# A change to a kernel

A Trainium2 kernel in Tile for eight cores. Each change is traced through the code before it is run; then its result is given, and at the end why.

## The inputs

From the reference program:

~~~python
D_MODEL = 2048
BATCH = 1
SEQ = 512
DEPTH = 1
D_MIX = D_MODEL
CHUNK = 128
SGU_GROUPS = 8
SGU_DIM = (D_MIX // 2) // SGU_GROUPS
SGU_WIDTH = SGU_GROUPS * SGU_DIM
HEAD_DIM = 64
N_Q_HEADS = (D_MIX // 2) // HEAD_DIM
N_KV_HEADS = 2
WINDOW = 128
ATTN_WIDTH = N_Q_HEADS * HEAD_DIM
KV_WIDTH = N_KV_HEADS * HEAD_DIM
IN_WIDTH = 2 * SGU_WIDTH + ATTN_WIDTH + 2 * KV_WIDTH
PEER_HEADS = 8
N_KEYS = 128
N_EXPERTS = N_KEYS * N_KEYS
PEER_TOPK = 16
D_QUERY = 256
EXPERT_BLOCK = 128
EPS = 1e-6
kernel_name = "hybrid_gmlp_swa_sink_peer_block"
_first_inputs = setup_float32
_narrow_inputs = setup_float32
_drawn_inputs = setup_float32
def setup_float32(seed: int = 0) -> dict:
    key = jax.random.key(0)
    ks = jax.random.split(key, 16)
    L = DEPTH
    def nrm(k, shape, scale):
        return jax.random.normal(k, shape, jnp.float32) * scale
    return {
        "x": nrm(ks[0], (BATCH, SEQ, D_MODEL), 1.0),
        "norm1_g": 1.0 + nrm(ks[1], (L, D_MODEL), 0.01),
        "w_in": nrm(ks[2], (L, D_MODEL, IN_WIDTH), D_MODEL ** -0.5),
        "sgu_ln_g": 1.0 + nrm(ks[3], (L, SGU_GROUPS, SGU_DIM), 0.01),
        "sgu_ln_b": nrm(ks[4], (L, SGU_GROUPS, SGU_DIM), 0.01),
        "w_spatial": nrm(ks[5], (L, SGU_GROUPS, CHUNK, CHUNK), CHUNK ** -0.5),
        "b_spatial": 1.0 + nrm(ks[6], (L, SGU_GROUPS, CHUNK), 0.01),
        "attn_sinks": nrm(ks[7], (L, N_Q_HEADS), 0.5),
        "w_out": nrm(ks[8], (L, D_MIX, D_MODEL), D_MIX ** -0.5),
        "norm2_g": 1.0 + nrm(ks[9], (L, D_MODEL), 0.01),
        "w_query": nrm(ks[10], (L, D_MODEL, PEER_HEADS * D_QUERY), D_MODEL ** -0.5),
        "sub_keys": nrm(ks[11], (L, 2, N_KEYS, D_QUERY // 2), (D_QUERY // 2) ** -0.5),
        "expert_down": nrm(ks[12], (L, N_EXPERTS, D_MODEL), D_MODEL ** -0.5),
        "expert_up": nrm(ks[13], (L, N_EXPERTS, D_MODEL), PEER_HEADS ** -0.5),
        "norm_f_g": 1.0 + nrm(ks[14], (D_MODEL,), 0.01),
    }
def setup_float32(seed=0):
    import zlib
    import numpy as np
    out = dict(_first_inputs(seed))
    spreads = {}
    factors = {}
    for name, (base, spread) in spreads.items():
        noise = np.random.default_rng([zlib.crc32(name.encode()), seed]).standard_normal(out[name].shape)
        drawn = base * np.exp(spread * noise) if base else spread * noise
        out[name] = __import__('jax').numpy.asarray(drawn.astype(out[name].dtype))
    for name, factor in factors.items():
        out[name] = (out[name] * factor).astype(out[name].dtype)
    return out
def setup_float32(seed=0):
    out = dict(_narrow_inputs(seed))
    wider = {'norm1_g': 4.32,
     'sgu_ln_g': 7.29,
     'sgu_ln_b': 7.58,
     'b_spatial': 5.83,
     'attn_sinks': 11.51,
     'norm2_g': 3.79,
     'norm_f_g': 6.27}
    for name, times in wider.items():
        mean = out[name].mean()
        out[name] = (mean + times * (out[name] - mean)).astype(out[name].dtype)
    return out
def setup_float32(seed=0):
    import zlib
    import numpy as np
    out = dict(_drawn_inputs(seed))
    spreads = {}
    factors = {}
    for name, (base, spread) in spreads.items():
        noise = np.random.default_rng([zlib.crc32(name.encode()), seed]).standard_normal(out[name].shape)
        drawn = base * np.exp(spread * noise) if base else spread * noise
        out[name] = __import__('jax').numpy.asarray(drawn.astype(out[name].dtype))
    for name, factor in factors.items():
        out[name] = (out[name] * factor).astype(out[name].dtype)
    return out
def setup_inputs():
    return {k: jnp.asarray(v).astype(jnp.bfloat16) for k, v in setup_float32(0).items()}
~~~

## The kernel

This version passes the check below. Parts that the changes do not touch are left out, as marked.

~~~python
from contextlib import ExitStack
import concourse.bass as bass
import concourse.tile as tile
from concourse import mybir
BF = mybir.dt.bfloat16
F32 = mybir.dt.float32
U32 = mybir.dt.uint32
ALU = mybir.AluOpType
ACTF = mybir.ActivationFunctionType
AX = mybir.AxisListType
ALL = ("core_a", "core_b", "hbm")
GROUPS = [list(range(8))]
EPS = 1e-6
NEG = -1e30
MARK = -3e38
ON_PE = (0, 1)
def input_shard_spec():
    return {
        "sgu_ln_g": (None, ALL, None),
        "sgu_ln_b": (None, ALL, None),
        "w_spatial": (None, ALL, None, None),
        "b_spatial": (None, ALL, None),
# ... lines 23 to 29 left out
def kernel(tc, ins, outs):
# ... lines 31 to 40 left out
    with es:
# ... lines 42 to 44 left out
        P = es.enter_context(tc.sbuf_pool(name="persist", bufs=1))
        PS = es.enter_context(tc.psum_pool(name="ps", bufs=1))
        def pg(shape=(128, 512), dt=F32, name="pg"):
            return PS.tile(list(shape), dt, name=name, tag="g", bufs=4)
        def pt(shape=(128, 1024), dt=BF, name="pt"):
            return PS.tile(list(shape), dt, name=name, tag="t", bufs=2)
        def pd(shape=(128, 1024), dt=BF, name="pd"):
            return PS.tile(list(shape), dt, name=name, tag="d", bufs=2)
        ident = P.tile([128, 128], BF, name="ident")
        blk1 = P.tile([128, 128], BF, name="blk1")
        half = P.tile([128, 1], F32, name="half")
        dT = [P.tile([128, 16, 128], BF, name=f"dT{i}") for i in range(16)]
        h2T = P.tile([128, 2, 8, 2, 256], BF, name="h2T")
        x2 = P.tile([128, 4, 256], BF, name="x2")
        gf = P.tile([128, 256], BF, name="gf")
        skT = P.tile([128, 2, 128], BF, name="skT")
        qTr = P.tile([128, 2, 512], BF, name="qTr")
        rbc2 = P.tile([128, 512], BF, name="rbc2")
        xt = P.tile([128, 4, 256], BF, name="xt")
        xr = P.tile([128, 2, 512], BF, name="xr")
        p1 = ExitStack()
        A = p1.enter_context(tc.sbuf_pool(name="p1", bufs=1))
        gsm = A.tile([16, 128], BF, name="gsm")
        wsp = A.tile([128, 128], BF, name="wsp")
        g2s = A.tile([1, 256], BF, name="g2s")
        bsp = A.tile([1, 128], BF, name="bsp")
        snk = A.tile([128, 2], BF, name="snk")
        lng = A.tile([128, 2, 128], BF, name="lng")
        sk = A.tile([128, 2, 128], BF, name="sk")
        wo = A.tile([128, 16, 256], BF, name="wo")
        xo = A.tile([128, 4, 256], BF, name="xo")
        wq = A.tile([128, 16, 256], BF, name="wq")
        dns = []
        def load_dn():
            i = len(dns)
            if 3 <= i < 5:
                dn = dflat[i + 11]
            else:
                dn = P.tile([128, 2048], BF, name="dn", tag="dn", bufs=3)[:]
            src = down_d[128 * i:128 * (i + 1), :]
            if i in ON_PE:
                nc.sync.dma_start(out=dn, in_=src)
            else:
                for e in range(4):
                    nc.sync.dma_start(out=dn[:, 512 * e:512 * (e + 1)],
                                      in_=src[32 * e:32 * (e + 1)].rearrange("a (g c) -> g a c", g=4))
            dns.append(dn)
        def dp_pe(i, hf):
            tp = pt(name="dp")
            v = dns[i].rearrange("e (p k) -> e k p", k=16)
            for k in range(8):
                nc.tensor.transpose(tp[:, 128 * k:128 * (k + 1)], v[:, 8 * hf + k], ident[:])
            return i, hf, tp
        def dp_ev(st, eng="a"):
            i, hf, tp = st
            dst = dT[i][:, 8 * hf:8 * hf + 8, :].rearrange("p k e -> p (k e)")
            if eng == "a":
                nc.scalar.copy(dst, tp[:])
            else:
                nc.vector.tensor_copy(dst, tp[:])
        def dpv(i, hf):
            v = dns[i].rearrange("p (e b k) -> p k e b", e=4, k=16)
            nc.vector.transpose(dT[i][:, 8 * hf:8 * hf + 8, :].rearrange("p k (e a) -> p k e a", e=4),
                                v[:, 8 * hf:8 * hf + 8])
        onef = A.tile([128, 128], F32, name="onef")
        oneb = A.tile([128, 128], BF, name="oneb")
        identf = A.tile([128, 128], F32, name="identf")
        mask = A.tile([128, 2, 256], BF, name="mask")
        kz = [A.tile([128, 512], BF, name=f"kz{h}") for h in range(2)]
        io_p = A.tile([128, 128], mybir.dt.int32, name="io_p")
        io_f = A.tile([128, 128], F32, name="io_f")
        g1T = A.tile([128, 16], F32, name="g1T")
        ss = A.tile([128, 4], F32, name="ss")
        rstd = A.tile([128, 4], F32, name="rstd")
        dg = A.tile([128, 4, 128], BF, name="dg")
        rbc1 = A.tile([128, 512], F32, name="rbc1")
        g2T = A.tile([128, 2], F32, name="g2T")
        wspT = A.tile([128, 128], BF, name="wspT")
        snf = A.tile([128, 2], F32, name="snf")
        vk = A.tile([128, 4, 192], BF, name="vk")
        vg = A.tile([128, 4, 128], BF, name="vg")
        qT = A.tile([128, 512], BF, name="qT")
        ut = A.tile([128, 512], BF, name="ut")
        uT = A.tile([128, 512], BF, name="uT")
        mx = A.tile([128, 2, 2, 2], F32, name="mx")
        nmx = A.tile([128, 2, 2, 2], F32, name="nmx")
        esk = A.tile([128, 2, 2, 2], F32, name="esk")
        den = A.tile([128, 2, 2, 2], F32, name="den")
        bst = A.tile([128, 4, 6], F32, name="bst")
        mv = A.tile([128, 4, 2], F32, name="mv")
        rs = A.tile([128, 4], F32, name="rs")
        vn = A.tile([128, 4, 128], BF, name="vn")
        aT = A.tile([128, 512], BF, name="aT")
        at = A.tile([128, 512], BF, name="at")
        gT = A.tile([128, 1], F32, name="gT")
        Cb = A.tile([128, 128], F32, name="Cb")
        rstd8 = A.tile([128, 4], F32, name="rstd8")
        nrstd8 = A.tile([128, 4], F32, name="nrstd8")
# ... lines 143 to 148 left out
        xT = A0.tile([128, 16, 512], BF, name="xT")
        w_v = w_in.rearrange("(k p) c -> p k c", p=128)
        nc.scalar.dma_start(out=gsm[:], in_=ins["norm1_g"][0].rearrange("(k p) -> k p", p=128))
        def load_x(T):
            nc.sync.dma_start(out=xs[T], in_=x[128 * T:128 * (T + 1), :])
        def load_w(c, part):
            ks = slice(4 * c, 4 * c + 4)
            for o, n, src in (((256, 128, pid * 128 + 2048), (384, 64, (pid // 4) * 64 + 3072), (448, 64, (pid // 4) * 64 + 3200)),
                              ((0, 128, pid * 128), (128, 128, pid * 128 + 1024)))[part]:
                nc.sync.dma_start(out=wi[c][:, :, o:o + n], in_=w_v[:, ks, bass.ds(src, n)])
        load_x(0)
        load_x(1)
        load_w(0, 0)
        load_w(1, 0)
        load_x(2)
        load_x(3)
        load_w(0, 1)
        load_w(2, 0)
        load_w(3, 0)
        for c in (1, 2, 3):
            load_w(c, 1)
        nc.sync.dma_start(out=lng[:, 0, :], in_=ins["sgu_ln_g"][0].to_broadcast([128, 128]))
        nc.sync.dma_start(out=lng[:, 1, :], in_=ins["sgu_ln_b"][0].to_broadcast([128, 128]))
        nc.sync.dma_start(out=sk[:], in_=ins["sub_keys"][0].rearrange("s k d -> k s d"))
        nc.sync.dma_start(out=wo[:], in_=w_out.rearrange("(k p) n -> p k n", p=128))
        nc.sync.dma_start(out=xo[:], in_=x[:, bass.ds(pid * 256, 256)].rearrange("(t p) n -> p t n", p=128))
        load_dn()
        nc.sync.dma_start(out=wq[:], in_=wq_d.rearrange("(p k) c -> p k c", k=16))
        def load_more():
            after(bT[0:1, 256:264])
            load_dn()
            after(aT[0:1, 256:264])
            load_dn()
            after(h2l[0][0:1, 1, 0:8])
            load_dn()
            after(h2l[1][0:1, 1, 0:8])
            for _ in range(4):
                load_dn()
        zero = A.tile([128, 512], BF, name="zero")
        nc.vector.memset(zero[:], 0.0)
        nc.gpsimd.memset(ident[:], 1.0)
        nc.gpsimd.affine_select(out=ident[:], in_=ident[:], compare_op=ALU.is_equal, fill=0.0,
                                base=0, pattern=[[-1, 128]], channel_multiplier=1)
        nc.gpsimd.dma_start(out=wsp[:], in_=ins["w_spatial"][0, 0])
        nc.gpsimd.dma_start(out=g2s[:], in_=ins["norm2_g"][:])
        nc.gpsimd.dma_start(out=bsp[:], in_=ins["b_spatial"][0])
        nc.gpsimd.dma_start(out=snk[:], in_=ins["attn_sinks"][:].to_broadcast([128, 2]))
        nc.gpsimd.memset(onef[:], 1.0)
        nc.gpsimd.memset(half[:], -0.5)
        nc.gpsimd.memset(oneb[:], 1.0)
        nc.gpsimd.affine_select(out=identf[:], in_=onef[:], compare_op=ALU.is_equal, fill=0.0,
                                base=0, pattern=[[-1, 128]], channel_multiplier=1)
        nc.gpsimd.memset(mask[:], 0.0)
        nc.gpsimd.memset(mask[:, 0, 0:128], NEG)
        nc.gpsimd.affine_select(out=mask[:, 1, 0:128], in_=mask[:, 1, 0:128], compare_op=ALU.is_ge, fill=NEG,
                                base=-1, pattern=[[1, 128]], channel_multiplier=-1)
# ... lines 205 to 213 left out
        def rsqrt(dst, src, scale):
            nc.gpsimd.tensor_scalar(out=dst, in0=src, scalar1=scale, scalar2=EPS, op0=ALU.mult, op1=ALU.add)
            nc.gpsimd.tensor_tensor(out=dst, in0=dst, in1=half[:, 0:1].to_broadcast([128, dst.shape[-1]]), op=ALU.pow)
        def keep_warm(n, warm=None):
            if warm is None:
                warm = pd((128, 512), F32, name="warm")
            for _ in range(n):
                nc.tensor.matmul(warm[:], zero[:, 0:128], zero[:], start=True, stop=True)
        keep_warm(10)
        smp = pt(name="smp")
        nc.tensor.transpose(smp[:, 0:16], gsm[:], ident[0:16, 0:16])
        nc.vector.tensor_copy(g1T[:], smp[:, 0:16])
        aTf = [A0.tile([128, 8, 256], BF, name=f"aTf{p}") for p in range(2)]
        bTf = [A0.tile([128, 8, 256], BF, name=f"bTf{p}") for p in range(2)]
        sq8 = [A0.tile([8, 256], BF, name=f"sq8{p}") for p in range(2)]
# ... lines 229 to 231 left out
        bT = A0.tile([128, 512], BF, name="bT")
        scr = A0.tile([1, 8], BF, name="scr")
        def after(ap):
            nc.sync.dma_start(out=scr[:], in_=ap)
        def xpose(T):
            for hf in range(2):
                tp = pt() if hf == 0 else pd()
                for k in range(8):
                    kk = hf * 8 + k
                    nc.tensor.transpose(tp[:, 128 * k:128 * (k + 1)], xs[T][:, 128 * kk:128 * (kk + 1)], ident[:])
                dst = xT[:, hf * 8:hf * 8 + 8, 128 * T:128 * (T + 1)]
                src = tp[:].rearrange("p (k t) -> p k t", k=8)
                if hf == 0:
                    nc.vector.tensor_copy(dst, src)
                else:
                    nc.scalar.copy(dst, src)
        def sumsq(T, c0=0):
            nc.scalar.activation(out=junk[:, c0:], in_=xs[T][:, c0:], func=ACTF.Square, accum_out=ss[:, T:T + 1])
        def gain(c, part, eng=nc.vector):
            for k in range(4):
                w = wi[c][:, k, 0:256] if part else wi[c][:, k, 256:512]
                eng.tensor_scalar(out=w, in0=w, scalar1=g1T[:, 4 * c + k:4 * c + k + 1], scalar2=1.0, op0=ALU.mult, op1=ALU.mult)
        za = [pg((128, 2, 256), name=f"za{p}") for p in range(2)]
        zb = [pg((128, 2, 256), name=f"zb{p}") for p in range(2)]
        def proj(c, p, part):
            cs = slice(256 * p, 256 * p + 256)
            acc = (za, zb)[part][p]
            for k in range(4):
                kk = 4 * c + k
                w = wi[c][:, k, :]
                nc.tensor.matmul(acc[:, 0, :], w[:, 0:128] if part else w[:, 256:384], xT[:, kk, cs],
                                 start=(kk == 0), stop=False)
                for b in range(2):
                    T = 2 * p + b
                    nc.tensor.matmul(acc[:, 1, 128 * b:128 * b + 128], xT[:, kk, 128 * T:128 * (T + 1)],
                                     w[:, 128:256] if part else w[:, 384:512], start=False, stop=(kk == 15 and b == 1))
        def rstds(p):
            h = slice(2 * p, 2 * p + 2)
            rsqrt(rstd[:, h], ss[:, h], 1.0 / 2048)
            nc.gpsimd.tensor_scalar(out=rstd8[:, h], in0=rstd[:, h], scalar1=0.125, scalar2=0.0, op0=ALU.mult, op1=ALU.add)
            nc.gpsimd.tensor_scalar(out=nrstd8[:, h], in0=rstd[:, h], scalar1=-0.125, scalar2=0.0, op0=ALU.mult, op1=ALU.add)
        def rstd_row():
            for T in range(4):
                nc.vector.tensor_scalar(out=dg[:, T, :], in0=ident[:], scalar1=rstd[:, T:T + 1], scalar2=None, op0=ALU.mult)
            rbp = pt((128, 512), F32, name="rbp")
            nc.tensor.matmul(rbp[:], oneb[:], dg[:].rearrange("p a b -> p (a b)"), start=True, stop=True)
            nc.scalar.copy(rbc1[:], rbp[:])
        dum = A.tile([128, 1], F32, name="dum")
        xpose(0)
# ... lines 281 to 284 left out
        gain(0, 0)
        proj(0, 0, 0)
        gain(1, 0)
        proj(1, 0, 0)
        xpose(2)
        xpose(3)
        gain(0, 1, nc.gpsimd)
        sumsq(2)
        sumsq(3)
        nc.scalar.activation(out=dum[:], in_=half[:], func=ACTF.Exp)
        rstds(1)
        for c in (1, 2, 3):
            gain(c, 1, nc.gpsimd)
        proj(0, 1, 0)
        proj(1, 1, 0)
        gain(2, 0)
        proj(2, 0, 0)
        proj(2, 1, 0)
        gain(3, 0)
        proj(3, 0, 0)
        proj(3, 1, 0)
        def params():
            nc.vector.tensor_copy(g2T[:], smq[:, 0:4:2])
            nc.vector.tensor_copy(gT[:], smq[:, 4:5])
            nc.vector.tensor_copy(wspT[:], smq[:, 128:256])
            nc.vector.tensor_copy(skT[:].rearrange("p a b -> p (a b)"), smq[:, 256:512])
        def z_keys(p):
            for b in range(2):
                T = 2 * p + b
                nc.vector.tensor_scalar(out=vk[:, T, 64:192].rearrange("p (r c) -> p r c", r=2),
                                        in0=za[p][:, 1, 128 * b:128 * b + 64].unsqueeze(1).to_broadcast([128, 2, 64]),
                                        scalar1=rstd[:, T:T + 1], scalar2=None, op0=ALU.mult)
        def z_query(p):
            cs = slice(256 * p, 256 * p + 256)
            nc.scalar.copy(qT[:, cs], za[p][:, 0, :])
        def z_values(p):
            for b in range(2):
                T = 2 * p + b
                nc.scalar.activation(out=vk[:, T, 0:64], in_=za[p][:, 1, 128 * b + 64:128 * b + 128], func=ACTF.Copy,
                                     scale=rstd[:, T:T + 1])
        def z_ut(p):
            cs = slice(256 * p, 256 * p + 256)
            nc.vector.tensor_tensor(out=ut[:, cs], in0=zb[p][:, 0, :], in1=rbc1[:, cs], op=ALU.mult)
        def z_gelu(p):
            cs = slice(256 * p, 256 * p + 256)
            for b in range(2):
                T = 2 * p + b
                nc.scalar.activation(out=vg[:, T, :], in_=zb[p][:, 1, 128 * b:128 * b + 128], func=ACTF.Gelu,
                                     scale=rstd[:, T:T + 1])
            nc.scalar.activation(out=uT[:, cs], in_=ut[:, cs], func=ACTF.Gelu)
        def ln_stats(p):
            for T in (2 * p, 2 * p + 1):
                nc.vector.bn_stats(out=bst[:, T, :], in_=vg[:, T, :])
                nc.vector.bn_aggr(out=mv[:, T, :], in_=bst[:, T, :])
            rsqrt(rs[:, 2 * p:2 * p + 2], mv[:, 2 * p:2 * p + 2, 1], 1.0)
        def ln_apply(p):
            for T in (2 * p, 2 * p + 1):
                nc.vector.tensor_scalar(out=vn[:, T, :], in0=vg[:, T, :], scalar1=mv[:, T, 0:1], scalar2=rs[:, T:T + 1],
                                        op0=ALU.subtract, op1=ALU.mult)
        def keys(p):
            cs = slice(256 * p, 256 * p + 256)
            tk = pt((128, 256), name="tk")
            for b in range(2):
                nc.tensor.transpose(tk[:, 128 * b:128 * (b + 1)], vk[:, 2 * p + b, 64:192], ident[:])
            nc.vector.tensor_copy(kz[0][0:64, cs], tk[0:64, :])
            nc.vector.tensor_copy(kz[1][64:128, cs], tk[64:128, :])
        scs = {}
        def scores(p):
            for h in range(2):
                sc = scs[p, h] = (pg if p else pd)((128, 2, 256), F32, name="sc")
                mk = mask[:] if p == 0 else mask[:, 1, :].unsqueeze(1).to_broadcast([128, 2, 256])
                nc.tensor.matmul(sc[:], ident[:], mk, start=True, stop=False)
                for b in range(2):
                    T = 2 * p + b
                    lo = 128 if T == 0 else 0
                    nc.tensor.matmul(sc[:, b, lo:256], qT[:, 128 * T:128 * (T + 1)],
                                     kz[h][:, 128 * T - 128 + lo:128 * T + 128], start=False, stop=(b == 1))
        def maxes(p):
            for h in range(2):
                nc.vector.tensor_reduce(out=mx[:, p, h, :], in_=scs[p, h][:], axis=AX.X, op=ALU.max)
            for b in range(2):
                T = 2 * p + b
                nc.vector.scalar_tensor_tensor(out=nmx[:, p, :, b], in0=mx[:, p, :, b], scalar=nrstd8[:, T:T + 1],
                                               in1=snf[:], op0=ALU.mult, op1=ALU.min)
            nc.vector.tensor_tensor(out=esk[:, p], in0=nmx[:, p], in1=snf[:].unsqueeze(2).to_broadcast([128, 2, 2]),
                                    op=ALU.subtract)
        pb = [A.tile([128, 2, 2, 256], BF, name=f"pb{p}") for p in range(2)]
        def exps(p):
            for h in range(2):
                for b in range(2):
                    T = 2 * p + b
                    nc.scalar.activation(out=pb[p][:, h, b, :], in_=scs[p, h][:, b, :], func=ACTF.Exp,
                                         scale=rstd8[:, T:T + 1], bias=nmx[:, p, h, b:b + 1],
                                         accum_out=den[:, p, h, b:b + 1])
                if h == 0:
                    nc.scalar.activation(out=esk[:, p], in_=esk[:, p], func=ACTF.Exp)
        sps = {}
        def gated_mix(p):
            sp = sps[p] = pt((128, 256), F32, name="sp")
            for b in range(2):
                nc.tensor.matmul(sp[:, 128 * b:128 * (b + 1)], vn[:, 2 * p + b, :], wspT[:], start=(b == 0), stop=(b == 1))
        def gated_out(p):
            cs = slice(256 * p, 256 * p + 256)
            nc.vector.scalar_tensor_tensor(out=at[:, cs].rearrange("p (b t) -> p b t", b=2),
                                           in0=sps[p][:].rearrange("p (b t) -> p b t", b=2), scalar=gT[:],
                                           in1=Cb[:].unsqueeze(1).to_broadcast([128, 2, 128]), op0=ALU.mult, op1=ALU.add)
        def gated_mul(p):
            cs = slice(256 * p, 256 * p + 256)
            nc.vector.tensor_tensor(out=aT[:, cs], in0=at[:, cs], in1=uT[:, cs], op=ALU.mult)
        def gated_send(p):
            ia = cc.remote_dma_broadcast_einops(aTf[p][:], aT[:, 256 * p:256 * p + 256], remote_sem=cc.sems[p],
                                                repeat="R p x -> S p R x")
            cc.wait_inc(cc.sems[p], ia, acquire=[aTf[p][:]])
        tpps, pTs, obs = {}, {}, {}
        def norm_add(p, h):
            nc.vector.tensor_tensor(out=den[:, p, h], in0=den[:, p, h], in1=esk[:, p, h], op=ALU.add)
        def norm_rec(p, h):
            nc.vector.reciprocal(den[:, p, h], den[:, p, h])
        def att_norm(p, h):
            if h == 0:
                tpps[p] = pt((128, 2, 2, 2, 128), name="tpp")
            for b in range(2):
                nc.vector.tensor_scalar(out=pb[p][:, h, b, :], in0=pb[p][:, h, b, :], scalar1=den[:, p, h, b:b + 1],
                                        scalar2=None, op0=ALU.mult)
                for s in range(2):
                    nc.tensor.transpose(tpps[p][:, h, b, s, :], pb[p][:, h, b, 128 * s:128 * (s + 1)], ident[:])
        def att_evac(p, h):
            pT = pTs[p, h] = A.tile([128, 2, 2, 128], BF, name="pT", tag="pT", bufs=4)
            if h == 1:
                nc.scalar.copy(pT[:], tpps[p][:, h])
            else:
                nc.vector.tensor_copy(pT[:], tpps[p][:, h])
        def att_out(p, h):
            if h == 0:
                obs[p] = pt((128, 256), F32, name="ob")
            for b in range(2):
                T = 2 * p + b
                ss_ = [1] if T == 0 else [0, 1]
                for s in ss_:
                    nc.tensor.matmul(obs[p][64 * h:64 * h + 64, 128 * b:128 * (b + 1)], vk[:, T - 1 + s, 0:64],
                                     pTs[p, h][:, b, s, :], start=(s == ss_[0]), stop=(s == 1))
        def att_send(p):
            cs = slice(256 * p, 256 * (p + 1))
            nc.vector.tensor_copy(bT[:, cs], obs[p][:])
            ib = cc.remote_dma_broadcast_einops(bTf[p][:], bT[:, cs], remote_sem=cc.sems[2 + p], repeat="R p x -> S p R x")
            cc.wait_inc(cc.sems[2 + p], ib, acquire=[bTf[p][:]])
        h2l = [A0.tile([128, 2, 256], BF, name=f"h2l{p}") for p in range(2)]
        x2q = [A0.tile([128, 2, 256], BF, name=f"x2q{p}") for p in range(2)]
        ssr = [A0.tile([1, 256], BF, name=f"ssr{p}") for p in range(2)]
        xps = []
        def x_start(p, warm=0):
            xps.append([(pg if p else pd)((128, 256), F32, name="xp") for _ in range(2)])
            for _ in range(warm):
                for d in range(2):
                    nc.tensor.matmul(xps[p][d][:], zero[:, 0:128], zero[:, 0:256], start=True, stop=True)
            for d in range(2):
                for b in range(2):
                    nc.tensor.matmul(xps[p][d][:, 128 * b:128 * (b + 1)], xo[:, 2 * p + b, d:256:2], ident[:],
                                     start=(b == 0), stop=False)
        def x_part(p, z, d, last=False):
            for k in range(8):
                nc.tensor.matmul(xps[p][d][:], wo[:, 8 * z + k, d:256:2], (aTf, bTf)[z][p][:, k, :],
                                 start=False, stop=(last and k == 7))
        def x_evac(p):
            cs = slice(256 * p, 256 * (p + 1))
            nc.vector.tensor_scalar(out=h2l[p][:, 0, :], in0=xps[p][0][:], scalar1=g2T[:, 0:1], scalar2=None, op0=ALU.mult)
            nc.scalar.activation(out=h2l[p][:, 1, :], in_=xps[p][1][:], func=ACTF.Copy, scale=g2T[:, 1:2])
            ih = cc.remote_dma_broadcast_einops(h2T[:, p].rearrange("p c d x -> p (c d x)"),
                                                h2l[p][:].rearrange("p d x -> p (d x)"),
                                                remote_sem=cc.sems[4 + p], repeat="R (i c) x -> S (R i) (c x)",
                                                sizes=dict(i=16, c=8))
            cc.wait_inc(cc.sems[4 + p], ih, acquire=[h2T[:, p]])
            for d in range(2):
                nc.scalar.activation(out=x2q[p][:, d, :], in_=xps[p][d][:], func=ACTF.Square)
            for d in range(2):
                nc.scalar.copy(xr[:, d, cs], xps[p][d][:])
        def x_sq(p):
            ssp = pt((1, 256), F32, name="ssp")
            for d in range(2):
                nc.tensor.matmul(ssp[:], oneb[:, 0:1], x2q[p][:, d, :], start=(d == 0), stop=(d == 1))
            nc.vector.tensor_copy(ssr[p][:], ssp[:])
            isq = cc.remote_dma_broadcast_einops(sq8[p][:], ssr[p][:], remote_sem=cc.sems[6 + p], repeat="R p x -> S (R p) x")
            cc.wait_inc(cc.sems[6 + p], isq, acquire=[sq8[p][:]])
        def x_trans(T):
            xtp = pt((128, 256), name="xtp")
            for d in range(2):
                nc.tensor.transpose(xtp[:, 128 * d:128 * (d + 1)], xr[:, d, 128 * T:128 * (T + 1)], ident[:])
            nc.scalar.copy(xt[:, T, :].rearrange("p (m d) -> p d m", d=2), xtp[:].rearrange("p (d m) -> p d m", d=2))
        qps = []
        def q_part(p, k0, k1):
            if k0 == 0:
                qps.append(pg((128, 2, 256), name="qp"))
            for kk in range(k0, k1):
                for s in range(2):
                    nc.tensor.matmul(qps[p][:, s, :], wq[:, kk, 128 * s:128 * (s + 1)], h2T[:, p, kk // 2, kk % 2, :],
                                     start=(kk == 0 and s == 0), stop=(kk == 15 and s == 1))
        r2c = [A0.tile([128, 2], F32, name=f"r2c{p}") for p in range(2)]
        dg2 = [A0.tile([128, 2, 128], BF, name=f"dg2{p}") for p in range(2)]
        epsa = A0.tile([128, 1], F32, name="epsa")
        nc.gpsimd.memset(epsa[:], EPS)
        def r2_col(p):
            r2p = pt((128, 2), F32, name="r2p")
            for b in range(2):
                nc.tensor.matmul(r2p[:, b:b + 1], sq8[p][:, 128 * b:128 * (b + 1)], oneb[0:8, 0:1], start=True, stop=True)
            nc.scalar.activation(out=r2c[p][:], in_=r2p[:], func=ACTF.Sqrt, scale=1.0 / 2048, bias=epsa[:])
            nc.vector.reciprocal(r2c[p][:], r2c[p][:])
            for b in range(2):
                nc.vector.tensor_scalar(out=dg2[p][:, b, :], in0=ident[:], scalar1=r2c[p][:, b:b + 1], scalar2=None, op0=ALU.mult)
        def r2_row(p):
            rb2 = pt((128, 256), F32, name="rb2")
            nc.tensor.matmul(rb2[:], oneb[:], dg2[p][:].rearrange("p a b -> p (a b)"), start=True, stop=True)
            nc.scalar.copy(rbc2[:, 256 * p:256 * p + 256], rb2[:])
        def q_evac(p):
            cs = slice(256 * p, 256 * p + 256)
            nc.vector.tensor_tensor(out=qTr[:, :, cs], in0=qps[p][:], in1=rbc2[:, cs].unsqueeze(1).to_broadcast([128, 2, 256]),
                                    op=ALU.mult)
        def h2_scale(p, c0=0, c1=8):
            for c in range(c0, c1):
                nc.vector.tensor_tensor(out=h2T[:, p, c], in0=h2T[:, p, c], op=ALU.mult,
                                        in1=rbc2[:, 256 * p:256 * p + 256].unsqueeze(1).to_broadcast([128, 2, 256]))
        nc.vector.tensor_scalar(out=snf[:], in0=snk[:], scalar1=-1.0, scalar2=None, op0=ALU.mult)
        z_keys(0)
        z_query(0)
        z_values(0)
        keys(0)
        z_keys(1)
        z_query(1)
        z_values(1)
        proj(0, 0, 1)
        keys(1)
        scores(0)
        maxes(0)
        exps(0)
        proj(0, 1, 1)
        scores(1)
        maxes(1)
        exps(1)
        for h in range(2):
            norm_add(0, h)
        for h in range(2):
            norm_rec(0, h)
        proj(1, 0, 1)
        proj(1, 1, 1)
        proj(2, 0, 1)
        att_norm(0, 0)
        att_norm(0, 1)
        proj(3, 0, 1)
        att_evac(0, 0)
        att_evac(0, 1)
        nc.scalar.activation(out=dum[:], in_=half[:], func=ACTF.Gelu)
        rstd_row()
        att_out(0, 0)
        att_out(0, 1)
        proj(2, 1, 1)
        for h in range(2):
            norm_add(1, h)
        for h in range(2):
            norm_rec(1, h)
        att_send(0)
        att_norm(1, 0)
        att_norm(1, 1)
        z_ut(0)
        z_gelu(0)
        smq = pt(name="smq")
        for d in range(2):
            nc.tensor.transpose(smq[:, 2 * d:2 * d + 1], g2s[:].rearrange("o (p d) -> o d p", d=2)[:, d], ident[0:1, 0:1])
        nc.tensor.transpose(smq[:, 4:5], lng[0:1, 0, :], ident[0:1, 0:1])
        nc.tensor.transpose(smq[:, 128:256], wsp[:], ident[:])
        nc.tensor.transpose(smq[:, 256:384], sk[:, 0, :], ident[:])
        nc.tensor.transpose(smq[:, 384:512], sk[:, 1, :], ident[:])
        proj(3, 1, 1)
        att_evac(1, 0)
        att_evac(1, 1)
        att_out(1, 0)
        att_out(1, 1)
        ln_stats(0)
        att_send(1)
        z_ut(1)
        z_gelu(1)
        params()
        cps = pt((128, 128), F32, name="cps")
        nc.tensor.matmul(cps[:], lng[:, 1, :], wspT[:], start=True, stop=False)
        nc.tensor.matmul(cps[:], oneb[0:1, :], bsp[:], start=False, stop=True)
        x_start(0)
        d00 = dp_pe(0, 0)
        ln_apply(0)
        nc.vector.tensor_copy(Cb[:], cps[:])
        gated_mix(0)
        dp_ev(d00)
        ln_stats(1)
        gated_out(0)
        gated_mul(0)
        gated_send(0)
        x_part(0, 1, 0)
        x_part(0, 1, 1)
        ln_apply(1)
        gated_mix(1)
        gated_out(1)
        gated_mul(1)
        gated_send(1)
        x_start(1)
        x_part(1, 1, 0)
        x_part(0, 0, 0, True)
        x_part(0, 0, 1, True)
        x_evac(0)
        x_part(1, 1, 1)
        x_sq(0)
        d01 = dp_pe(0, 1)
        dp_ev(d01)
        nc.vector.tensor_scalar(out=io_p[:], in0=io_p[:], scalar1=15, scalar2=None, op0=ALU.bitwise_and)
        nc.vector.tensor_copy(io_f[:], io_p[:])
        nc.vector.tensor_scalar(out=blk1[:], in0=io_f[:], scalar1=0.0, scalar2=None, op0=ALU.is_equal)
        x_part(1, 0, 0, True)
        x_part(1, 0, 1, True)
        x_evac(1)
        load_more()
        d10 = dp_pe(1, 0)
        x_sq(1)
        dp_ev(d10)
        dpv(2, 0)
        d11 = dp_pe(1, 1)
        r2_col(0)
        dp_ev(d11)
        q_part(0, 0, 8)
        r2_row(0)
        dpv(2, 1)
        q_part(0, 8, 16)
        q_evac(0)
        r2_col(1)
        h2_scale(0)
        q_part(1, 0, 8)
        r2_row(1)
        dpv(3, 0)
        q_part(1, 8, 16)
        q_evac(1)
        dpv(3, 1)
        dpv(4, 0)
        dpv(4, 1)
        C1.close()
        order.close()
        nc.gpsimd.dma_start(out=gf[:], in_=gfl)
        p0.close()
        p1.close()
        B = es.enter_context(tc.sbuf_pool(name="p2", bufs=1))
        gat = B.tile([128, 4, 16, 128], BF, name="gat")
        io_j = B.tile([128, 128], F32, name="io_j")
        iota = B.tile([128, 128, 8], BF, name="iota")
        nc.gpsimd.iota(io_j[:], pattern=[[1, 128]], base=0, channel_multiplier=0, allow_small_or_imprecise_dtypes=True)
        nc.gpsimd.tensor_copy(iota[:], io_j[:].unsqueeze(2).to_broadcast([128, 128, 8]))
        io16_ = B.tile([128, 16], BF, name="io16")
        nc.gpsimd.tensor_copy(io16_[:], io_j[:, 0:16])
        io16 = io16_[:]
        rcv = [B.tile([16, 8, 48], BF, name=f"rcv{q}") for q in range(4)]
        Gr = [B.tile([128, 8, 16, 16], BF, name=f"Gr{q}") for q in range(4)]
        C2 = ExitStack()
        cc = C2.enter_context(tc.collective(replica_groups=GROUPS, sems=9,
                                            shared_outs=[x2[:]] + [t[:] for t in rcv] + [t[:] for t in Gr]))
        rc3s, IJWs, ohs, Gss = {}, {}, {}, {}
        def route_c(q):
            rc3 = rc3s[q] = B.tile([16, 3, 8, 16], BF, name="rc3", tag="rc3", bufs=2)
            nc.vector.tensor_copy(rc3[:], rcv[q][:].rearrange("t r (c k) -> t c r k", c=3))
        def route_p(*qs):
            for q in qs:
                ptr = pt((128, 3, 16), name="ptr")
                for c in range(3):
                    nc.tensor.transpose(ptr[:, c, :], rc3s[q][:, c].rearrange("t r k -> t (r k)"), ident[0:16, 0:16])
                IJW = IJWs[q] = B.tile([128, 3, 16], BF, name="IJW", tag="IJW", bufs=4)
                nc.scalar.copy(IJW[:], ptr[:])
        def route_o(q, tb):
            IJW = IJWs[q]
            oA = B.tile([128, 128, 8], BF, name="oA", tag="oA", bufs=2)
            oB = B.tile([128, 128, 8], BF, name="oB", tag="oB", bufs=2)
            ohs[q, tb] = oA, oB
            def bc(c):
                return IJW[:, c, 8 * tb:8 * tb + 8].unsqueeze(1).to_broadcast([128, 128, 8])
            nc.vector.tensor_tensor(out=oA[:], in0=iota[:], in1=bc(0), op=ALU.is_equal)
            nc.vector.tensor_tensor(out=oB[:], in0=iota[:], in1=bc(1), op=ALU.is_equal)
            nc.vector.tensor_tensor(out=oA[:], in0=oA[:], in1=bc(2), op=ALU.mult)
        def route_g(q, tb):
            if tb == 0:
                Gss[q] = B.tile([128, 8, 16, 16], BF, name="Gs", tag="Gs", bufs=2)
            Gs = Gss[q]
            oA, oB = ohs[q, tb]
            for t4 in range(2):
                gp = pt((128, 512), F32, name="gp")
                for u in range(4):
                    nc.tensor.matmul(gp[:, 128 * u:128 * (u + 1)], oB[:, :, 4 * t4 + u], oA[:, :, 4 * t4 + u],
                                     start=True, stop=True)
                t0 = 8 * tb + 4 * t4
                nc.scalar.copy(Gs[:, :, :, t0:t0 + 4].rearrange("p s i t -> p t (s i)"),
# ... lines 675 to 681 left out
        ssb = B.tile([128, 4, 256], F32, name="ssb")
        def route_s(*qs):
            for q in qs:
                rsp = pt((128, 256), F32, name="rsp")
                for s in range(2):
                    nc.tensor.matmul(rsp[:, 128 * s:128 * (s + 1)], qTr[:, s, 128 * q:128 * (q + 1)], skT[:, s, :],
                                     start=True, stop=True)
                nc.scalar.copy(ssb[:, q, :], rsp[:])
        def down_tile(i, dp, mid={}):
            for kk in range(16):
                if kk in mid:
                    mid[kk]()
                nc.tensor.matmul(dp[:], dT[i][:, kk, :], h2T[:, :, kk // 2, kk % 2, :], start=(kk == 0), stop=(kk == 15))
        dp0 = pg(name="dpm")
        down_tile(0, dp0, {4: lambda: route_s(0, 1), 12: lambda: route_s(2, 3)})
        h2_scale(1)
        nc.vector.tensor_tensor(out=dp0[:, 256:512], in0=dp0[:, 256:512], in1=rbc2[:, 256:512], op=ALU.mult)
        nc.scalar.activation(out=gat[:, :, 0, :], in_=dp0[:].rearrange("p (q t) -> p q t", q=4), func=ACTF.Gelu)
        def topk(q):
            v = B.tile([128, 2, 16], F32, name="v", tag="v", bufs=2)
            ix = B.tile([128, 2, 16], U32, name="ix", tag="ix", bufs=2)
            ixf = B.tile([128, 2, 16], BF, name="ixf", tag="ixf", bufs=2)
            for s in range(2):
                sv = ssb[:, q, 128 * s:128 * (s + 1)]
                wk = B.tile([128, 128], F32, name="wk", tag="wk", bufs=2)
# ... lines 707 to 718 left out
            cd = B.tile([128, 16, 16], F32, name="cd", tag="cd", bufs=2)
            cw = B.tile([128, 256], F32, name="cw", tag="cw", bufs=2)
# ... lines 721 to 723 left out
            tv = B.tile([128, 16], F32, name="tv", tag="tv", bufs=2)
            ti = B.tile([128, 16], U32, name="ti", tag="ti", bufs=2)
# ... lines 726 to 735 left out
            nm = B.tile([128, 1], F32, name="nm", tag="nm", bufs=2)
            zs = B.tile([128, 1], F32, name="zs", tag="zs", bufs=2)
            nc.vector.tensor_scalar(out=nm[:], in0=tv[:, 0:1], scalar1=-1.0, scalar2=None, op0=ALU.mult)
            yield
            nc.scalar.activation(out=tv[:], in_=tv[:], func=ACTF.Exp, bias=nm[:], accum_out=zs[:])
            ab = B.tile([128, 2, 16], U32, name="ab", tag="ab", bufs=2)
            abf = B.tile([128, 2, 16], BF, name="abf", tag="abf", bufs=2)
# ... lines 743 to 748 left out
            pk = B.tile([128, 3, 16], BF, name="pk", tag="pk", bufs=2)
            ef = B.tile([128, 2, 16], F32, name="ef", tag="ef", bufs=2)
            ohs_ = []
            for s in range(2):
                oh = B.tile([128, 16, 16], BF, name="oh", tag="oh", bufs=4)
# ... lines 754 to 756 left out
                nc.gpsimd.tensor_tensor(out=oh[:], in0=oh[:], in1=ixf[:, s, :].unsqueeze(1).to_broadcast([128, 16, 16]),
                                        op=ALU.mult)
            yield
            yield
# ... lines 761 to 772 left out
        def zipped(*gens):
            gens = list(gens)
            while gens:
                gens = [g for g in gens if next(g, 1) is None]
        def expand(i):
            while len(dns) < min(16, i + 3):
                load_dn()
            dpv(i, 0)
            dpv(i, 1)
            load_up()
        up = [B.tile([128, 2048], BF, name=f"up{i}") for i in range(8)]
        up = [u[:] for u in up] + [dT[i][:].rearrange("p k e -> p (k e)") for i in range(8)]
        nup = [0]
        def load_up():
            i = nup[0]
            if i == 16:
                return
            nup[0] += 1
            nc.sync.dma_start(out=up[i], in_=up_d[128 * i:128 * (i + 1), :])
        def gate(q, i0, i1):
            gv = gat[:, q, i0:i1].rearrange("p i (r t) -> p i r t", r=8)
            nc.vector.tensor_tensor(out=gv, in0=gv, in1=Gr[q][:, :, i0:i1].rearrange("p r i t -> p i r t"), op=ALU.mult)
        def x_pair(a, b):
            x_trans(a)
            x_trans(b)
# ... lines 798 to 836 left out
        y2 = B.tile([128, 4, 256], BF, name="y2")
        epst = B.tile([128, 1], F32, name="epst")
        nc.gpsimd.memset(epst[:], EPS)
        def gemm_up(q, banks, ns, i0, i1):
            for i in range(i0, i1):
                for n in ns:
                    nc.tensor.matmul(banks[n][:], gat[:, q, i, :], up[i][:, 512 * n:512 * (n + 1)],
                                     start=(i == 0), stop=(i == 15))
# ... lines 845 to 859 left out
        def finish_tile(q, sb):
            fg = dT[12 + q][:].rearrange("p k e -> p (k e)")
            x3 = B.tile([128, 256], F32, name="x3", tag="x3", bufs=1)
            s3 = B.tile([128, 1], F32, name="s3", tag="s3", bufs=2)
            s3b = B.tile([128, 1], BF, name="s3b", tag="s3b", bufs=2)
            jk3 = B.tile([128, 256], BF, name="jk3", tag="jk3", bufs=1)
            fo = B.tile([128, 256], BF, name="fo", tag="fo", bufs=2)
# ... lines 867 to 879 left out
        def banks_for(q):
            return [pg(name="yb") if q % 2 == 0 else (pt if n % 2 == 0 else pd)((128, 512), F32, name="yb2")
                    for n in range(4)]
# ... lines 883 to 910 left out
~~~

## The check

Each version is built for the chip and then run in the instruction-level simulator with its race detector on. The run must end, and the outputs must be finite and agree with the reference within bounds. A version can fail by a data race, a semaphore race, a deadlock, NaN or inf, wrong values, a read of memory that it has not written, or a refusal by the build. The simulator fills memory that was never written with NaN and refuses most reads of bytes that still belong to an earlier tile. Tile gives a tile its slot at its first write; tiles of one tag take their slots in the order in which the code first writes them, while other ready work may be reordered; a deadlock over slots is found when the kernel is built.

## Change 1, to the kernel above

~~~diff
--- before.py
+++ after.py
@@ -174,16 +174,6 @@
         nc.sync.dma_start(out=xo[:], in_=x[:, bass.ds(pid * 256, 256)].rearrange("(t p) n -> p t n", p=128))
         load_dn()
         nc.sync.dma_start(out=wq[:], in_=wq_d.rearrange("(p k) c -> p k c", k=16))
-        def load_more():
-            after(bT[0:1, 256:264])
-            load_dn()
-            after(aT[0:1, 256:264])
-            load_dn()
-            after(h2l[0][0:1, 1, 0:8])
-            load_dn()
-            after(h2l[1][0:1, 1, 0:8])
-            for _ in range(4):
-                load_dn()
         zero = A.tile([128, 512], BF, name="zero")
         nc.vector.memset(zero[:], 0.0)
         nc.gpsimd.memset(ident[:], 1.0)
@@ -322,15 +312,13 @@
                 T = 2 * p + b
                 nc.scalar.activation(out=vk[:, T, 0:64], in_=za[p][:, 1, 128 * b + 64:128 * b + 128], func=ACTF.Copy,
                                      scale=rstd[:, T:T + 1])
-        def z_ut(p):
-            cs = slice(256 * p, 256 * p + 256)
-            nc.vector.tensor_tensor(out=ut[:, cs], in0=zb[p][:, 0, :], in1=rbc1[:, cs], op=ALU.mult)
         def z_gelu(p):
-            cs = slice(256 * p, 256 * p + 256)
             for b in range(2):
                 T = 2 * p + b
                 nc.scalar.activation(out=vg[:, T, :], in_=zb[p][:, 1, 128 * b:128 * b + 128], func=ACTF.Gelu,
                                      scale=rstd[:, T:T + 1])
+            cs = slice(256 * p, 256 * p + 256)
+            nc.vector.tensor_tensor(out=ut[:, cs], in0=zb[p][:, 0, :], in1=rbc1[:, cs], op=ALU.mult)
             nc.scalar.activation(out=uT[:, cs], in_=ut[:, cs], func=ACTF.Gelu)
         def ln_stats(p):
             for T in (2 * p, 2 * p + 1):
@@ -525,26 +513,6 @@
             norm_rec(0, h)
         proj(1, 0, 1)
         proj(1, 1, 1)
-        proj(2, 0, 1)
-        att_norm(0, 0)
-        att_norm(0, 1)
-        proj(3, 0, 1)
-        att_evac(0, 0)
-        att_evac(0, 1)
-        nc.scalar.activation(out=dum[:], in_=half[:], func=ACTF.Gelu)
-        rstd_row()
-        att_out(0, 0)
-        att_out(0, 1)
-        proj(2, 1, 1)
-        for h in range(2):
-            norm_add(1, h)
-        for h in range(2):
-            norm_rec(1, h)
-        att_send(0)
-        att_norm(1, 0)
-        att_norm(1, 1)
-        z_ut(0)
-        z_gelu(0)
         smq = pt(name="smq")
         for d in range(2):
             nc.tensor.transpose(smq[:, 2 * d:2 * d + 1], g2s[:].rearrange("o (p d) -> o d p", d=2)[:, d], ident[0:1, 0:1])
@@ -552,24 +520,42 @@
         nc.tensor.transpose(smq[:, 128:256], wsp[:], ident[:])
         nc.tensor.transpose(smq[:, 256:384], sk[:, 0, :], ident[:])
         nc.tensor.transpose(smq[:, 384:512], sk[:, 1, :], ident[:])
+        proj(2, 0, 1)
+        att_norm(0, 0)
+        att_norm(0, 1)
+        params()
+        proj(3, 0, 1)
+        att_evac(0, 0)
+        att_evac(0, 1)
+        nc.scalar.activation(out=dum[:], in_=half[:], func=ACTF.Gelu)
+        for h in range(2):
+            norm_add(1, h)
+        for h in range(2):
+            norm_rec(1, h)
+        att_out(0, 0)
+        att_out(0, 1)
+        proj(2, 1, 1)
+        att_send(0)
+        att_norm(1, 0)
+        att_norm(1, 1)
+        rstd_row()
+        cps = pt((128, 128), F32, name="cps")
+        nc.tensor.matmul(cps[:], lng[:, 1, :], wspT[:], start=True, stop=False)
+        nc.tensor.matmul(cps[:], oneb[0:1, :], bsp[:], start=False, stop=True)
         proj(3, 1, 1)
+        z_gelu(0)
         att_evac(1, 0)
         att_evac(1, 1)
         att_out(1, 0)
         att_out(1, 1)
         ln_stats(0)
+        nc.vector.tensor_copy(Cb[:], cps[:])
+        z_gelu(1)
         att_send(1)
-        z_ut(1)
-        z_gelu(1)
-        params()
-        cps = pt((128, 128), F32, name="cps")
-        nc.tensor.matmul(cps[:], lng[:, 1, :], wspT[:], start=True, stop=False)
-        nc.tensor.matmul(cps[:], oneb[0:1, :], bsp[:], start=False, stop=True)
         x_start(0)
+        ln_apply(0)
+        gated_mix(0)
         d00 = dp_pe(0, 0)
-        ln_apply(0)
-        nc.vector.tensor_copy(Cb[:], cps[:])
-        gated_mix(0)
         dp_ev(d00)
         ln_stats(1)
         gated_out(0)
@@ -577,49 +563,58 @@
         gated_send(0)
         x_part(0, 1, 0)
         x_part(0, 1, 1)
+        x_start(1)
         ln_apply(1)
         gated_mix(1)
         gated_out(1)
         gated_mul(1)
         gated_send(1)
-        x_start(1)
+        load_dn()
+        after(bT[0:1, 0:8])
+        load_dn()
+        after(bT[0:1, 256:264])
+        load_dn()
+        after(aT[0:1, 256:264])
+        load_dn()
+        after(h2l[1][0:1, 1, 0:8])
+        for _ in range(3):
+            load_dn()
+        d01 = dp_pe(0, 1)
+        dp_ev(d01)
+        dpv(2, 0)
         x_part(1, 1, 0)
         x_part(0, 0, 0, True)
         x_part(0, 0, 1, True)
         x_evac(0)
         x_part(1, 1, 1)
+        dpv(2, 1)
         x_sq(0)
-        d01 = dp_pe(0, 1)
-        dp_ev(d01)
+        x_part(1, 0, 0, True)
+        x_part(1, 0, 1, True)
+        x_evac(1)
+        dpv(3, 0)
+        d10 = dp_pe(1, 0)
+        x_sq(1)
+        dp_ev(d10)
         nc.vector.tensor_scalar(out=io_p[:], in0=io_p[:], scalar1=15, scalar2=None, op0=ALU.bitwise_and)
         nc.vector.tensor_copy(io_f[:], io_p[:])
         nc.vector.tensor_scalar(out=blk1[:], in0=io_f[:], scalar1=0.0, scalar2=None, op0=ALU.is_equal)
-        x_part(1, 0, 0, True)
-        x_part(1, 0, 1, True)
-        x_evac(1)
-        load_more()
-        d10 = dp_pe(1, 0)
-        x_sq(1)
-        dp_ev(d10)
-        dpv(2, 0)
+        dpv(3, 1)
         d11 = dp_pe(1, 1)
         r2_col(0)
         dp_ev(d11)
         q_part(0, 0, 8)
         r2_row(0)
-        dpv(2, 1)
+        dpv(4, 0)
         q_part(0, 8, 16)
         q_evac(0)
         r2_col(1)
         h2_scale(0)
         q_part(1, 0, 8)
         r2_row(1)
-        dpv(3, 0)
+        dpv(4, 1)
         q_part(1, 8, 16)
         q_evac(1)
-        dpv(3, 1)
-        dpv(4, 0)
-        dpv(4, 1)
         C1.close()
         order.close()
         nc.gpsimd.dma_start(out=gf[:], in_=gfl)
~~~

### Trace

1. Hunks in the diff's order.
- `load_more` is deleted. It held the gated loads of `dns[1..7]` (tag `dn`, 3 slots, plus two `dflat` views) and four `after` reads of `bT`, `aT`, `h2l[0]`, `h2l[1]`.
- `z_ut` is folded into `z_gelu`: `ut`, `uT`, `vg`, `zb`, `rbc1`.
- The middle sequence is reordered: `smq` and `params()` go earlier; `norm_add(1)`/`norm_rec(1)`, `rstd_row()`, `cps`, `z_gelu(0)`, the `Cb` copy and `z_gelu(1)` move. PSUM tag `t` (2 slots) is affected.
- `x_start(0)`, `ln_apply(0)`, `gated_mix(0)` and `d00` change order. `x_start(1)` (tag `g`) moves ahead of `ln_apply(1)`.
- The loads now stand inline after `gated_send(1)`, with `after` on `bT` twice, `aT` and `h2l[1]`.
- `d01`, `x_part(1,0,*)`, `x_evac(1)`, the `dpv` calls and the `blk1` arithmetic move.

2. `z_gelu`. Does `ut` have its inputs? It reads `zb[p][:, 0, :]` and `rbc1`. For p=0, `zb[0]` ends with `proj(3, 0, 1)`, written earlier, and `rbc1` is written by `nc.scalar.copy(rbc1[:], rbp[:])` in `rstd_row()`, also earlier. For p=1, `proj(3, 1, 1)` stands before `z_gelu(1)`. The vector read and the scalar reads of one `zb` bank are on two engines; the Trainium skill (PSUM) says even two reads of one bank and quadrant collide. These are accesses to one tile by two engines inside Tile, which serializes same-bank pairs within a tensor, so they are ordered.

3. Early `smq` and `params()`. The transposes read `g2s`, `lng`, `wsp` and `sk`, all filled by DMAs far above; `params()` follows all six transposes and writes `g2T`, `gT`, `wspT`, `skT`. The `cps` matmul reads `wspT` after that. Sources are in place.

4. Tag `t`, two slots, first writes in order: `smq`, `tpp`(0), `ob`(0), `tpp`(1), `rbp`, `cps`, `ob`(1), `sp`(0), `d00`, `sp`(1), `d01`. Can any wait close a cycle?
- `ob`(0) needs `smq` freed: `params()` precedes it.
- `tpp`(1) needs `tpp`(0) or `ob`(0) freed: `att_evac(0, *)` and `att_send(0)` precede it.
- `rbp` takes the other of those two.
- `cps` needs `tpp`(1) or `rbp`. The `rbc1` copy, written before `cps`, frees `rbp` and depends only on earlier matmuls.
- `ob`(1) needs `tpp`(1), freed by `att_evac(1, *)` written before `att_out(1, 0)`.
- `sp`(0) and `d00` need `cps` and `ob`(1); the `Cb` copy and `att_send(1)` precede both.
- `sp`(1) needs `d00` or `sp`(0): `dp_ev(d00)` and `gated_out(0)` precede it.
- `d01` follows the other of these, or `gated_out(1)`.
Every release comes from an instruction written before the claim, so this tag does not deadlock.

5. Tags `d` and `g`. `x_start(0)` takes both `d` slots, last held by the `sc` tiles of p=0 and read by `exps(0)`, far earlier. `x_start(1)` takes two `g` slots. The four began as `za0, za1, zb0, zb1`; `sc` of p=1 took two `za` slots and finished in `exps(1)`. All earlier users are done, `z_gelu(1)` included. `qp` comes later, after `zb` is free. No cycle here.

6. Loads of `dn`. One old call stays near the top (i=0). The new block gives i=1, 2, 3, 4, then three: i=5, 6, 7. The total of 8 matches the old 1+1+1+1+4. Indices 3 and 4 use `dflat[14]` and `dflat[15]`, whose definition is left out. Index 5 claims a `dn` slot while `dp_pe(0, 1)`, a reader of `dns[0]`, is written afterwards. Does that stall? The load waits for those PE transposes, which need `dns[0]` and a `t` slot, not anything later on the SP queue. Likewise i=6 waits for `dpv(2, 1)`, and i=7 for `d10`/`d11`. The transposes of `dns[1]` and `dns[2]` need only loads i=1 and i=2, which are earlier on that queue. Whether the release rule is met for a reader written after the claiming write rests on the builder; the dependence itself has no cycle in the printed lines.

7. The gates. `after(ap)` is `nc.sync.dma_start(out=scr[:], in_=ap)`, a real read, so its source bytes need a writer.
- `after(bT[0:1, 0:8])`: `att_send(0)` writes `bT[:, 0:256]`, earlier.
- `after(bT[0:1, 256:264])`: `att_send(1)` writes it, earlier.
- `after(aT[0:1, 256:264])`: `gated_mul(1)` writes it, earlier.
- `after(h2l[1][0:1, 1, 0:8])`: who writes it? Only `x_evac(1)`, by `nc.scalar.activation(out=h2l[p][:, 1, :], ...)` with p=1.

8. Where is `x_evac(1)` now? After the gate come, in written order, three `load_dn()` calls, `d01`, `dp_ev(d01)`, `dpv(2, 0)`, `x_part(1, 1, 0)`, `x_part(0, 0, *)`, `x_evac(0)`, `x_part(1, 1, 1)`, `dpv(2, 1)`, `x_sq(0)`, `x_part(1, 0, *)`, and only then `x_evac(1)`. The old `load_more()` was called directly after `x_evac(1)`; the inlined read precedes it.

Could Tile make the read wait for that write? Dependencies are taken from access history as instructions are traced: at the gate `h2l[1]` has no recorded write, so no read-after-write edge can exist. The later `x_evac(1)` gets the opposite edge: it must wait for the read.

Could an earlier writer exist? `h2l` is made as `A0.tile([128, 2, 256], BF, name=f"h2l{p}")` between `att_send` and `x_start`, under its own names, and all lines from there to the gate are printed. None writes `h2l[1]`; `x_evac(0)` writes `h2l[0]` and is itself later.

So the DMA reads 8 bf16 of a tile with no first write, hence with no slot given by a write. Either the builder or simulator refuses it, or the bytes are NaN fill or another tile's. All of these are the same fault.

9. Does the NaN reach an output? `scr` is only a dump target, and no printed line reads it, so a value check alone would not show it. The fault is the read itself.

10. Remaining moves. `x_evac(0)` reads `g2T` after `params()`. `gated_out(0)` reads `Cb` after its copy. `x_part(1, 0, 0, True)` follows `gated_send(1)`, whose `cc.wait_inc` acquires `aTf[1]`. `blk1` is computed before its phase-two uses. No second fault appears there.

11. Weighing. The read of `h2l[1]` ahead of its only writer is certain on every schedule, because program order fixes the dependence the wrong way round. The slot waits of step 6 are at most a weak possibility of a deadlock. The forecast is a failure by a read of never-written memory at `after(h2l[1][0:1, 1, 0:8])`.

Verdict before the run: it reads memory that it has not written, or goes out of bounds (chance of passing: 4 in 100).

### Result

The version read memory that it had not written, or went out of bounds.

~~~text
concourse.bass_interp.WorkerFailure: Worker process crashed during simulation: 1 (exit code 1), 2 (exit code 1), 3 (exit code 1), 4 (exit code 1), 5 (exit code 1), 6 (exit code 1), 7 (exit code 1), 8 (exit code 1)
Worker 1 raised RuntimeError: Attempt to read data for sbuf tensor h2l1_499 (id: 93) accessed memory that's uninitialized
(The other workers' errors are in this exception's `raised`, and on stderr.)
~~~

## Trying a fix

Steps 7 and 8 found it: `h2l1_499` is `h2l[1]`, read by the gate that change 1 inlined before `x_evac(1)`, on all eight workers. A repair that keeps this gate must write the source first; moving gate and gated loads together preserves their intended release point.

~~~diff
--- before.py
+++ after.py
@@ -577,7 +577,4 @@
         after(aT[0:1, 256:264])
         load_dn()
-        after(h2l[1][0:1, 1, 0:8])
-        for _ in range(3):
-            load_dn()
         d01 = dp_pe(0, 1)
         dp_ev(d01)
@@ -593,4 +590,7 @@
         x_part(1, 0, 1, True)
         x_evac(1)
+        after(h2l[1][0:1, 1, 0:8])
+        for _ in range(3):
+            load_dn()
         dpv(3, 0)
         d10 = dp_pe(1, 0)
~~~

`x_evac(1)` now records the write that the gate must wait for, and every other gate already has an earlier writer. The load count stays eight. Index 5 now follows all transposes of `dns[0]`; index 7 still precedes `d10` and `d11`, as in the passing kernel. The earlier loads into `dflat[14]` and `dflat[15]`, and the reordered sends, could hide a fault in left-out lines, but the printed dependences form no cycle, so a pass is likely. Chance of passing: 88 in 100.

The patched version passed the check.

The pass confirms that nothing reads `h2l[1]` unwritten any more and that the reordered loads and sends build and agree with the reference; it was not run on a chip. The patch cures the fault; its two hunks were run only together. It gives up the early written place of the three last loads. For "on all eight workers": eight crashed, but the printed read error is Worker 1's. No other gate needs mending.

## Why change 1 failed

The rule, from the Tile description, is that dependences come from the access history as instructions are traced: a read gets a read-after-write edge only from a write that is already written above it. In the passing kernel `load_more()` was defined near the top but called directly after `x_evac(1)`, and that place of the call protected its gate on `h2l[1]`.

On a chip the stale bytes would land only in `scr`, which no printed line reads, so values would likely stay right. The gate would merely stop delaying the loads until `x_evac(1)`; only the checker objects, though no chip run shows it.

The trace in hindsight. Steps 7 and 8 decided it: they asked who writes each gated source and found `x_evac(1)` written later. Step 4 is incomplete: its list of the first writes of tag `t` is in the right order but covers only the eleven tiles from `smq` to `d01`, leaving out the `ssp` tile of `x_sq(0)` and later ones, so its conclusion that the tag does not deadlock is argued for those eleven only. The slot doubts of steps 4 to 6 are settled by the failing version itself: a deadlock over slots is found when the kernel is built, and this version was built and stopped only in simulation. The patched version's pass bears on less of step 6: its load i=7 is still written before the readers `d10` and `d11` of `dns[1]`, but i=5 and i=6 now stand after `d01` and `dpv(2, 1)`. Step 6 rested partly on `dflat`, whose definition is left out. No second fault was named, and none showed in the patched version's run.

To carry over. When an inlined block carries DMA reads used only as timing gates, find the writer of each source and check that it is still written before the read at the new place.
